# A change to a kernel

A Trainium2 kernel in raw Bass. Each change is traced through the code before it is run; then its result is given, and at the end why.

## The inputs

From the reference program:

~~~python
D_MODEL = 1024
BATCH = 1
SEQ = 512
DEPTH = 1
N_HEADS = 8
HEAD_DIM = 64
ATTN_WIDTH = N_HEADS * HEAD_DIM
IDX_HEADS = 4
IDX_DIM = 64
TOPK_MAX = 256
Q_BLOCK = 128
POOL_WINDOWS = (2, 4, 8, 16)
POOL_GROUPS = 4
POOL_GROUP_DIM = 128
POOL_WIDTH = POOL_GROUPS * POOL_GROUP_DIM
D_FF = 2816
CONV_WIDTH = 3
EPS = 1e-6
N_MOD = 6
IN_SIZES = (ATTN_WIDTH, ATTN_WIDTH, ATTN_WIDTH,
            IDX_HEADS * IDX_DIM, IDX_DIM, IDX_HEADS,
            POOL_WIDTH,
            D_MODEL, D_MODEL)
IN_TOTAL = sum(IN_SIZES)
kernel_name = "hybrid_dsa_pool_convffn_block"
_drawn_inputs = setup_inputs
def setup_inputs(seed: int = 0) -> dict:
    key = jax.random.key(seed)
    ks = jax.random.split(key, 20)
    f = jnp.float32
    D = D_MODEL
    nrm = lambda k, shape, fan: jax.random.normal(k, shape, f) * (fan ** -0.5)
    return {
        "x": jax.random.normal(ks[0], (BATCH, SEQ, D), f),
        "c": jax.random.normal(ks[1], (BATCH, D), f),
        "w_ada": nrm(ks[2], (DEPTH, D, N_MOD * D), D) * 0.5,
        "b_ada": jax.random.normal(ks[3], (DEPTH, N_MOD * D), f) * 0.02,
        "norm1_g": 1.0 + 0.05 * jax.random.normal(ks[4], (DEPTH, D), f),
        "w_in": nrm(ks[5], (DEPTH, D, IN_TOTAL), D),
        "q_norm_g": 1.0 + 0.05 * jax.random.normal(ks[6], (DEPTH, HEAD_DIM), f),
        "k_norm_g": 1.0 + 0.05 * jax.random.normal(ks[7], (DEPTH, HEAD_DIM), f),
        "w_attn_br": nrm(ks[8], (DEPTH, ATTN_WIDTH, D), ATTN_WIDTH),
        "w_pool_grp": nrm(ks[9], (DEPTH, POOL_GROUPS, POOL_GROUP_DIM, POOL_GROUP_DIM), POOL_GROUP_DIM),
        "pool_scale": 1.0 + 0.1 * jax.random.normal(ks[10], (DEPTH, POOL_WIDTH), f),
        "w_pool_br": nrm(ks[11], (DEPTH, POOL_WIDTH, D), POOL_WIDTH),
        "w_out": nrm(ks[12], (DEPTH, D, D), D),
        "norm2_g": 1.0 + 0.05 * jax.random.normal(ks[13], (DEPTH, D), f),
        "w_up": nrm(ks[14], (DEPTH, D, 2 * D_FF), D),
        "conv_w": nrm(ks[15], (DEPTH, CONV_WIDTH, 2 * D_FF), CONV_WIDTH),
        "conv_b": jax.random.normal(ks[16], (DEPTH, 2 * D_FF), f) * 0.02,
        "w_down": nrm(ks[17], (DEPTH, D_FF, D), D_FF),
    }
def setup_inputs(seed=0):
    import zlib
    import numpy as np
    out = dict(_drawn_inputs(seed))
    spreads = {}
    factors = {'norm1_g': 3.005,
     'q_norm_g': 8.0,
     'k_norm_g': 8.0,
     'pool_scale': 3.569,
     'norm2_g': 3.736,
     'conv_b': 8.0}
    for name, (base, spread) in spreads.items():
        noise = np.random.default_rng([zlib.crc32(name.encode()), seed]).standard_normal(out[name].shape)
        drawn = base * np.exp(spread * noise) if base else spread * noise
        out[name] = __import__('jax').numpy.asarray(drawn.astype(out[name].dtype))
    for name, factor in factors.items():
        out[name] = (out[name] * factor).astype(out[name].dtype)
    return out
~~~

## The kernel

This version passes the check below. Parts that the changes do not touch are left out, as marked.

~~~python
from contextlib import ExitStack
import concourse.bass as bass
from concourse import mybir
F32 = mybir.dt.float32
F32R = mybir.dt.float32r
ALU = mybir.AluOpType
ACT = mybir.ActivationFunctionType
AX_X = mybir.AxisListType.X
P = 128
S, D, FF = 512, 1024, 2816
H, HD = 8, 64
IH = 4
TOPK = 128
TAPS = 3
EPS = 1e-6
NT = S // P
KD = D // P
KA = H * HD // P
KF = FF // P
NPAIR = H // 2
# ... lines 21 to 23 left out
C_Q, C_K, C_V, C_QI, C_KI = 0, 512, 1024, 1536, 1792
C_U = C_KI + HD + IH
C_GA, C_GP = C_U + 512, C_U + 512 + D
# ... lines 27 to 31 left out
NSTAGE = 3
NRING = 3
NBANK = 3
def slope(h):
    return 2.0 ** (-8.0 * (h + 1) / H)
def offset(i):
    return i * (i + 1) // 2 * P
NPAIRS = offset(NT)
# ... lines 40 to 46 stand in the diff
    return range(IH * (n - 1), IH * n) if n else ()
# ... lines 48 to 57 stand in the diff
        self.units = []
        self.unit = {}
        self.chunk = {}
        self.bank = []
        self.before = []
        self.drains = []
        self.last_use = []
        self.item_of = []
        self.mods = KD
    def mod(self, j, q):
# ... lines 68 to 70 left out
    def load(self, w, columns, k0, k1, names):
        self.items.append(("w", w, columns, k0, k1))
        for part, name in enumerate(names):
            self.units.append((k1 - k0, part))
            self.item_of.append(len(self.items) - 1)
            if name is not None:
                self.unit[name] = len(self.units) - 1
        self.last_use.append(("unit", len(self.units)))
# ... lines 79 to 85 stand in the diff
            self.chunk[name] = n
            self.drains.append(drain)
    def group(self, g):
        self.units.append((1, g))
        self.item_of.append(None)
        self.unit["mg", g] = len(self.units) - 1
        self.opens((("mg", g), "dve"))
    def pair(self, w, kind, m, c0, nk, drain):
        self.load(w, (c0 + m * P,), 0, nk, [(kind, m), (kind, m + 1)])
        self.opens(((kind, m), drain), ((kind, m + 1), drain))
def schedule():
    s = Schedule()
# ... lines 98 to 138 stand in the diff
    for m in range(KF):
        s.load("up", (m * P, FF + m * P), 0, KD, [("ua", m), ("ub", m)])
# ... lines 141 to 148 left out
def build_layer(nc, x, c, w_ada, b_ada, norm1_g, w_in, q_norm_g, k_norm_g, w_attn_br, w_pool_grp, pool_scale,
                w_pool_br, w_out, norm2_g, w_up, conv_w, conv_b, w_down, out):
    sch = schedule()
    drained_count = []
    so_far = {"act": 0, "dve": 0}
    for who in sch.drains:
# ... lines 155 to 166 left out
    with ExitStack() as ctx:
# ... lines 168 to 179 left out
        ident = place("ident", [P, P], F32)
# ... lines 181 to 186 left out
        mod = place("mod", [P, 6 * KD], F32)
        gs = place("gs", [P, 2, KD], F32)
        invn = place("invn", [P, PAD], F32)
        stat = place("stat", [P, 3, NT * 2 * H], F32)
        tstat = place("tstat", [P, 4, NT], F32)
        alibi = place("alibi", [P, NT * H], F32)
# ... lines 193 to 199 left out
        hT = place("hT", [P, 2, KD, S], F32R)
# ... lines 201 to 203 left out
        def arena(name, shape, dt, kb):
            return place(name, shape, dt, base + int(kb * K1))
# ... lines 206 to 210 left out
        ada_first = [[place(f"ada{q}_{j}", [P, 2, D], F32,
                            hT_at + n * 8 * K1 if n < 4 else base + (36, 44, 52, 64)[n - 4] * K1)
                      for j, n in enumerate((2 * q, 2 * q + 1))] for q in range(KD // 2)]
        qT = arena("qT", [P, 2, KA, S], F32R, 0)
# ... lines 215 to 233 stand in the diff
        pmean = [arena(f"pmean{n}", [P, S], F32, 72.25 + 2 * n) for n in range(2)]
        pooled = [arena(f"pooled{n}", [P, 2, S], F32R, (103, 80)[n]) for n in range(2)]
        mix = arena("mix", [P, 2, KA, S], F32R, 48)
        ypool = arena("ypool", [P, KD, S], F32, 64)
        pT = arena("pT", [P, 2, 2, S], F32R, 80)
        logit = arena("logit", [P, 2, S], F32, 93)
        prob = arena("prob", [P, 2, S], F32, 97)
        macc = arena("macc", [P, D], F32, 103)
# ... lines 242 to 252 stand in the diff
        ost = arena("ost", [P, 2, NT, P], F32, 96)
        banks = [ctx.enter_context(nc.psum_tensor(f"bank{n}", [P, S], F32)) for n in range(8)]
        SC, PT, OB = banks[3:5], banks[5:7], banks[7]
        HEADS = (OB, banks[2])
        def sem(name):
            return ctx.enter_context(nc.semaphore(name))
# ... lines 259 to 261 left out
        ada_last_in = [sem(f"ada_last_in{q}") for q in range(KD // 2)]
# ... lines 263 to 267 left out
        high = sem("high")
        low = sem("low")
        used = sem("used")
        drained = {"act": sem("drained_act"), "dve": sem("drained_dve")}
# ... lines 272 to 286 left out
        mod_first = sem("mod_first")
        mod_row = sem("mod_row")
        mod_turn = sem("mod_turn")
        mod_col = sem("mod_col")
        mod_ok = sem("mod_ok")
# ... lines 292 to 295 left out
        sq_used = sem("sq_used")
        qk_mean = sem("qk_mean")
        qk_root = sem("qk_root")
        qk_inv = sem("qk_inv")
        kroot_ok = sem("kroot_ok")
        kroot_t = sem("kroot_t")
# ... lines 302 to 318 left out
        p_ok = sem("p_ok")
# ... lines 320 to 332 left out
        pair_lo = sem("pair_lo")
        m_ok = sem("m_ok")
        m_hi = sem("m_hi")
        m_lo = sem("m_lo")
# ... lines 337 to 348 left out
            def did(self, ins, signal=None):
                signal = self.step if signal is None else signal
                self.n[id(signal)] = self.n.get(id(signal), 0) + 1
                ins.then_inc(signal, 1)
                self.last = (signal, self.n[id(signal)])
                return self.last
# ... lines 355 to 357 left out
        def bank(name):
            return banks[sch.bank[sch.chunk[name]]]
# ... lines 360 to 364 left out
        def await_bank(eng, name):
            before = sch.before[sch.chunk[name]]
            if before is not None:
                who, n = drained_count[before]
                eng.wait_ge(drained[who], n)
        landed = []
        slot_total = [0] * NSTAGE
        for n, item in enumerate(sch.items):
# ... lines 373 to 391 left out
        def _(sp):
# ... lines 393 to 416 left out
            def load_last(q):
                sp.dma_start(ada_last[q][:, :, :], ada[:, 2 * q:2 * q + 2, 5 * D:6 * D]
                             ).then_inc(ada_last_in[q], 16)
# ... lines 420 to 427 left out
            for r, src in ((V_Q, q_norm_g), (V_K, k_norm_g)):
                for half in range(2):
                    sp.dma_start(rows[r:r + 1, 0, half * HD:(half + 1) * HD], src).then_inc(rows_in, 16)
            load_first(1, 0)
            taps = conv_w[0].rearrange("j (m p) -> (j m) p", p=P)
            sp.dma_start(rows[:, 1, :], taps[0:P, :]).then_inc(rows_in, 16)
            sp.dma_start(rows[0:TAPS * 2 * KF - P, 2, :], taps[P:TAPS * 2 * KF, :]).then_inc(rows_in, 16)
            sp.dma_start(rows[TAPS * 2 * KF - P:(TAPS + 1) * 2 * KF - P, 2, :],
                         conv_b[0].rearrange("(m p) -> m p", p=P)).then_inc(rows_in, 16)
            sp.dma_start(wgrp[:, :, :], w_pool_grp[0].rearrange("g c d -> c g d")).then_inc(wgrp_in, 16)
            for q in range(1, KD // 2):
                for j in range(2):
# ... lines 440 to 453 stand in the diff
                sp.dma_start(out_v[:, :, m * P:(m + 1) * P], ost[:, m % 2, :, :]).then_inc(stored[m % 2], 16)
            for n in range(2):
                sp.wait_ge(stored[n], 16 * (KD // 2))
        @block.gpsimd
        def _(pool):
            pool.memset(ident[:, :], 0.0).then_inc(consts, 1)
            pool.memset(cap[:, :], -TAKEN_BELOW).then_inc(consts, 1)
# ... lines 461 to 488 left out
            def window_sums(g):
# ... lines 490 to 496 left out
                while have < WINDOWS[g]:
# ... lines 498 to 508 left out
                    src, have = dst, 2 * have
            def pooled_low(g):
                pool.wait_ge(p_hi, g + 1)
                pool.tensor_tensor(pooled[g % 2][:, 1, :], pmean[g % 2][:, :], pooled[g % 2][:, 0, :].bitcast(F32),
                                   ALU.subtract).then_inc(p_lo, 1)
            def k_low(m):
                pool.wait_ge(k_hi, m + 1)
                pool.tensor_tensor(kT[:, 1, m, :], knorm[:, m % 2, :], kT[:, 0, m, :].bitcast(F32),
                                   ALU.subtract).then_inc(k_lo, 1)
            def through(name):
                low_parts(sch.unit[name] + 1)
            def mod_rows(j, q):
# ... lines 521 to 527 stand in the diff
                    row = stage[:, item % NSTAGE, r * D:(r + 1) * D]
                    c_k = csil[:, k:k + 1].to_broadcast([P, D])
                    pool.wait_ge(mod_sum, KD * (j - 1) + k)
                    if k == 0:
                        pool.tensor_tensor(macc[:, :], row, c_k, ALU.mult).then_inc(mod_sum, 1)
                    else:
                        pool.tensor_tensor(row, row, c_k, ALU.mult).then_inc(mod_term, 1)
                        pool.wait_ge(mod_term, k)
# ... lines 536 to 563 stand in the diff
            me = Progress(act, act_step)
            made = [0]
            def high_parts(upto):
                while made[0] < min(upto, len(sch.units)):
# ... lines 568 to 570 left out
                    else:
                        await_item(act, sch.item_of[n])
# ... lines 573 to 577 left out
            def chunk(name):
                await_chunk(act, name)
                high_parts(sch.unit[name] + 1 + NRING)
# ... lines 581 to 626 left out
            def squared(n, name):
                if n >= 2:
                    act.wait_ge(sq_used, n - 1)
                me.did(act.activation(sq[:, n % 2, :], bank(name)[:, :], ACT.Square), sq_ok)
# ... lines 631 to 638 left out
            def v_high(m):
                act.wait_ge(v_t, m + 1)
                me.did(act.activation(vS[:, :, 0, 2 * m:2 * m + 2, :],
                                      PT[m % 2][:, :].rearrange("p (t h d) -> p t h d", t=NT, h=2), ACT.Copy), v_hi)
            def v_raw(m):
                chunk(("v", m))
                if m >= 2:
                    act.wait_ge(v_t, m - 1)
                me.did(act.activation(vraw[:, m % 2, :], bank(("v", m))[:, :], ACT.Copy), drained["act"])
            def mixed(g):
                name = ("mg", g)
                chunk(name)
                me.did(act.activation(mix[:, 0, g, :], bank(name)[:, :], ACT.Copy,
                                      scale=vec[:, V_POOL + g:V_POOL + g + 1]), part_hi)
            def k_spread(m):
# ... lines 654 to 663 stand in the diff
                me.did(act.activation(kT[:, 0, m, :], knorm[:, m % 2, :], ACT.Copy), k_hi)
            def u_raw(g):
                chunk(("u", g))
                if g >= 2:
                    act.wait_ge(p_ok, g - 1)
                me.did(act.activation(u[g % 2][:, PAD:PAD + S], bank(("u", g))[:, :], ACT.Copy), drained["act"])
            def pooled_high(g):
                act.wait_ge(p_ok, g + 1)
# ... lines 672 to 709 stand in the diff
                n = (i + 1) * P
# ... lines 711 to 714 left out
                me.did(act.activation(logit[:, t % 2, 0:n], dsel[:, offset(i):offset(i + 1)], ACT.Copy,
                                      scale=alibi[:, i * H + h:i * H + h + 1]), linear)
# ... lines 717 to 725 stand in the diff
                    act.wait_ge(pv_ok, 2 * NT * (m + 1))
                    me.did(act.activation(qT[:, 0, m, :], HEADS[m % 2][:, :], ACT.Copy), pair_hi)
# ... lines 728 to 739 left out
                if 2 <= t < STEPS + 2:
                    n = (step_of(t - 2)[1] + 1) * P
                    act.wait_ge(prob_t, t - 1)
                    if t == 2:
                        act.wait_ge(k_lo, KA)
                    if t >= 4:
# ... lines 746 to 771 stand in the diff
                if m >= 2:
# ... lines 773 to 775 left out
                    me.did(act.activation(tstat[:, 2, 0:1], ones[:, 0:1], ACT.Sqrt))
# ... lines 777 to 785 stand in the diff
                me.did(act.activation(y[:, m % 2, :], bank((kind, m))[:, :], ACT.Identity,
                                      bias=conv[:, TAPS * 2 * KF + col:TAPS * 2 * KF + col + 1],
                                      scale=conv[:, (TAPS - 1) * 2 * KF + col:(TAPS - 1) * 2 * KF + col + 1]), y_tap)
# ... lines 789 to 811 left out
        def _(dve):
# ... lines 813 to 824 left out
            def mod_row_of(j, k):
                q, r = divmod(k, 2)
                if j == 1:
# ... lines 828 to 833 stand in the diff
                        await_item(dve, item)
                    row = stage[:, item % NSTAGE, r * D:(r + 1) * D]
# ... lines 836 to 839 left out
                else:
                    dve.wait_ge(mod_sum, KD * (j - 1) + k)
                    me.did(dve.scalar_tensor_tensor(out=macc[:, :], in0=row, scalar=csil[:, k:k + 1],
                                                    in1=macc[:, :], op0=ALU.mult, op1=ALU.add), mod_sum)
            def mod_rows(j, q):
# ... lines 845 to 853 stand in the diff
                me.did(dve.tensor_tensor(mod[:, j * KD:(j + 1) * KD], src,
                                         vec[:, V_ADA + j * KD:V_ADA + (j + 1) * KD], ALU.add), mod_ok)
# ... lines 856 to 947 left out
            def v_low(m):
                dve.wait_ge(v_hi, m + 1)
                low_of(vS[:, :, 1, 2 * m:2 * m + 2, :], PT[m % 2][:, :].rearrange("p (t h d) -> p t h d", t=NT, h=2),
                       vS[:, :, 0, 2 * m:2 * m + 2, :], v_lo)
            def mixed(g):
                dve.wait_ge(part_hi, 4 + KA + g + 1)
                me.did(dve.scalar_tensor_tensor(out=mix[:, 1, g, :], in0=bank(("mg", g))[:, :],
                                                scalar=vec[:, V_POOL + g:V_POOL + g + 1], in1=mix[:, 0, g, :].bitcast(F32),
                                                op0=ALU.mult, op1=ALU.subtract), drained["dve"])
# ... lines 957 to 970 left out
            def k_normed(m):
                dve.wait_ge(kroot_t, m + 1)
# ... lines 973 to 980 left out
            top_rounds(2)
# ... lines 982 to 998 stand in the diff
                me.did(dve.tensor_scalar(dsel[:, offset(i):offset(i + 1)], row_of(work, i), TAKEN_BELOW, BIG,
                                         ALU.is_gt, ALU.mult))
            me.settle()
# ... lines 1002 to 1017 stand in the diff
                    n = (i + 1) * P
# ... lines 1019 to 1033 left out
                if 2 <= t < STEPS + 2:
                    n = (step_of(t - 2)[1] + 1) * P
                    dve.wait_ge(pt_hi, t - 1)
                    low_of(pT[:, t % 2, 1, 0:n], PT[t % 2][:, 0:n], pT[:, t % 2, 0, 0:n], pt_lo)
                if t >= 11 and t % (2 * NT) == 3:
# ... lines 1039 to 1046 stand in the diff
                    await_chunk(dve, name)
                    dve.wait_ge(drained["act"], drained_count[sch.chunk["gp", m]][1])
                    me.did(dve.scalar_tensor_tensor(out=ypool[:, m, :], in0=ypool[:, m, :], scalar=1.0,
                                                    in1=bank(name)[:, :], op0=ALU.add, op1=ALU.mult),
                           drained["dve"])
# ... lines 1052 to 1057 left out
            for m in range(KD):
                if m % 2 == 0:
                    mod_rows(3, m // 2)
                await_chunk(dve, ("ab", m))
# ... lines 1062 to 1068 stand in the diff
                if m:
                    merged_low(m - 1)
            merged_low(KD - 1)
            mod_vector(3)
            for m in range(KD):
                if m % 2 == 0:
                    mod_rows(4, m // 2)
                await_chunk(dve, ("wo", m))
                me.did(dve.scalar_tensor_tensor(out=xT[:, m, :], in0=bank(("wo", m))[:, :],
                                                scalar=mod[:, 2 * KD + m:2 * KD + m + 1], in1=xT[:, m, :],
                                                op0=ALU.mult, op1=ALU.add), drained["dve"])
# ... lines 1080 to 1086 left out
            def first_taps(kind, m, y):
                col = m if kind == "ua" else KF + m
                dve.wait_ge(y_tap, 2 * m + (1 if kind == "ua" else 2))
                for back in (1, 2):
# ... lines 1091 to 1093 left out
                    me.did(dve.scalar_tensor_tensor(out=y[:, m % 2, back:], in0=bank((kind, m))[:, 0:S - back],
                                                    scalar=w, in1=y[:, m % 2, back:], op0=ALU.mult, op1=ALU.add),
                           drained["dve"] if back == 2 else None)
# ... lines 1097 to 1099 left out
            for m in range(KF):
                first_taps("ua", m, ya)
                if m:
                    gu_low(m - 1)
                first_taps("ub", m, yb)
# ... lines 1105 to 1111 stand in the diff
                await_chunk(dve, ("dn", m))
                me.did(dve.scalar_tensor_tensor(out=xT[:, m, :], in0=bank(("dn", m))[:, :],
                                                scalar=mod[:, 5 * KD + m:5 * KD + m + 1], in1=xT[:, m, :],
                                                op0=ALU.mult, op1=ALU.add), drained["dve"])
        @block.tensor
        def _(pe):
            def high_products(n, out_bank, rhs, k0=0, first=True, ks=None):
                hi = unit_split(n, 0)
                pe.wait_ge(high, n + 1)
                for k in ks or range(sch.units[n][0]):
                    for part in range(2):
                        pe.matmul(out_bank[:, :], hi[:, k, :], rhs[:, part, k0 + k, :],
                                  start=first and k == 0 and part == 0, stop=False)
            def low_products(n, out_bank, rhs, k0=0, last=True, ks=None):
                nk = sch.units[n][0]
                lo = unit_split(n, 1)
                pe.wait_ge(low, n + 1)
                for k in ks or range(nk):
                    mm = pe.matmul(out_bank[:, :], lo[:, k, :], rhs[:, 0, k0 + k, :], start=False,
                                   stop=last and k == nk - 1)
                    if k == nk - 1:
                        mm.then_inc(used, 1)
            def product(name, rhs):
                await_bank(pe, name)
                high_products(sch.unit[name], bank(name), rhs)
                low_products(sch.unit[name], bank(name), rhs)
# ... lines 1138 to 1165 left out
            def spread_roots(which):
                pe.wait_ge(diag_ok, NT * (which + 1))
                for t in range(NT):
                    mm = pe.matmul(SC[0][:, t * P:(t + 1) * P], ones[:, :], diag[:, t, :], start=True, stop=True)
                mm.then_inc(root_b, 1)
            def row_products(q, rows_q, out_banks):
                for k in (2 * q, 2 * q + 1):
                    for half in range(2):
                        mm = pe.matmul(out_banks[half][0:1, :], csil[:, k:k + 1],
                                       rows_q[:, k % 2, half * S:(half + 1) * S], start=k == 0, stop=k == KD - 1)
                if q == KD // 2 - 1:
                    mm.then_inc(mod_first, 1)
            def row_turn(row, out_bank, n):
                pe.wait_ge(mod_row, 2 * n)
                for k in range(KD):
                    mm = pe.matmul(out_bank[:, k:k + 1], row[:, k * P:(k + 1) * P], ones[0:1, 0:1],
                                   start=True, stop=True)
                mm.then_inc(mod_turn, 1)
# ... lines 1184 to 1227 left out
            def squares(n):
                pe.wait_ge(sq_ok, n + 1)
                if n == 0:
                    pe.wait_ge(wi_ok, 1)
                for t in range(NT):
                    mm = pe.matmul(OB[:, t * 2 * H + 2 * n:t * 2 * H + 2 * n + 2], sq[:, n % 2, t * P:(t + 1) * P],
                                   halves[:, :], start=True, stop=True)
                mm.then_inc(sq_used, 1)
# ... lines 1236 to 1248 left out
            def v_turn(m):
                pe.wait_ge(drained["act"], drained_count[sch.chunk["v", m]][1])
                if m >= 2:
                    pe.wait_ge(v_lo, m - 1)
                for t in range(NT):
                    mm = pe.transpose(PT[m % 2][:, t * P:(t + 1) * P], vraw[:, m % 2, t * P:(t + 1) * P], ident[:, :])
                mm.then_inc(v_t, 1)
            def k_turn(m):
                pe.wait_ge(kroot_ok, m + 1)
# ... lines 1258 to 1264 stand in the diff
                product(("mg", g), pooled[g % 2][:, :, :].rearrange("p a (k n) -> p a k n", k=1))
            product(("u", 0), hT)
# ... lines 1267 to 1291 stand in the diff
                    h, i = step_of(t)
                    r = slice((h % 2) * HD, (h % 2 + 1) * HD)
                    if t % (2 * NT) == 0:
                        pe.wait_ge(k_lo, h // 2 + 1)
                    if t < 2:
                        pe.wait_ge(kn_ok, KA)
                    else:
                        pe.wait_ge(logit_ok, t - 1)
                    for a, b in THREE:
                        mm = pe.matmul(SC[t % 2][:, 0:(i + 1) * P], qT[r, a, h // 2, i * P:(i + 1) * P],
                                       kT[r, b, h // 2, 0:(i + 1) * P], start=(a, b) == (0, 0), stop=a == 1)
                    mm.then_inc(score, 1)
                if 2 <= t < STEPS + 2:
# ... lines 1305 to 1308 left out
                    for j in range(i + 1):
                        mm = pe.transpose(PT[t % 2][:, j * P:(j + 1) * P], prob[:, t % 2, j * P:(j + 1) * P],
                                          ident[:, :])
                    mm.then_inc(prob_t, 1)
                if filler(t):
                    name, part = filler(t)
                    if part == "high":
                        await_bank(pe, name)
                    (high_products if part == "high" else low_products)(
                        sch.unit[name], bank(name), mix if name[0] == "pb" else hT)
                if 3 <= t < STEPS + 3:
                    h, i = step_of(t - 3)
                    pe.wait_ge(pt_lo, t - 2)
# ... lines 1322 to 1328 stand in the diff
                    for j in range(i + 1):
                        for a, b in THREE:
                            v = vS[:, j, a, 2 * pair:2 * pair + 2, :].rearrange("p h d -> p (h d)")
                            mm = pe.matmul(HEADS[pair % 2][0:m, i * P:(i + 1) * P], v[:, 0:m],
# ... lines 1333 to 1378 stand in the diff
                    pe.wait_ge(out_ok, m - 1)
                for t in range(NT):
                    mm = pe.transpose(PT[m % 2][:, t * P:(t + 1) * P], xT[:, m, t * P:(t + 1) * P], ident[:, :])
                mm.then_inc(out_t, 1)
# ... lines 1383 to 1400 left out
def kernel(**inputs):
# ... lines 1402 to 1407 left out
    for name in _INS:
        a = _np.ascontiguousarray(inputs[name])
        arrays[f"in_{name}_dram"] = a
        args.append(nc.dram_tensor(f"in_{name}_dram", a.shape, _mybir.dt.from_np(a.dtype), kind="ExternalInput").ap())
    for i, (shape, dtype) in enumerate(_OUTS):
        dt = _mybir.dt.from_np(_np.dtype(dtype))
        args.append(nc.dram_tensor(f"out_{i}_dram", shape, dt, kind="ExternalOutput").ap())
# ... lines 1415 to 1418 left out
~~~

## The check

Each version is built for the chip and then run in the instruction-level simulator with its race detector on. The run must end, and the outputs must be finite and agree with the reference within bounds. A version can fail by a data race, a semaphore race, a deadlock, NaN or inf, wrong values, a read of memory that it has not written, or a refusal by the build. The simulator fills memory that was never written with NaN and refuses most reads of bytes that still belong to an earlier tile.

## Change 1, to the kernel above

~~~diff
--- before.py
+++ after.py
@@ -40,7 +40,8 @@
 STEPS = NT * H
 SLOTS = STEPS + 4
 ORDER = (0, 3, 1, 2)
-FILLERS = (("gp", 0), ("gp", 1), ("pb", 0), ("gp", 2), ("pb", 1), ("gp", 3), ("pb", 2), ("pb", 3))
+FILLERS = tuple((kind, m + n) for kind, m in (("gp", 2), ("pb", 0), ("gp", 4), ("pb", 2), ("gp", 6), ("pb", 4),
+                                              ("pb", 6), ("ga", 0), ("ga", 2)) for n in range(2))
 MC, WC = 480, NT * 2 * H
 ROW_LOADS = 11
 def index_steps(n):
@@ -48,10 +49,7 @@
 def step_of(t):
     return t // NT ^ 1, ORDER[t % NT]
 def filler(t):
-    if t >= STEPS:
-        return ("ga", (t - STEPS) // 2), "low" if t % 2 else "high"
-    kind, p = FILLERS[t // 4]
-    return (kind, 2 * p + t // 2 % 2), "low" if t % 2 else "high"
+    return FILLERS[t // 2], "low" if t % 2 else "high"
 class Schedule:
     def __init__(self):
         self.items = []
@@ -79,7 +77,7 @@
     def opens(self, *named):
         for name, drain in named:
             n = len(self.chunk)
-            banks = NBANK - 1 if name[0] in ("gp", "pb") or name in (("mg", NT - 1), ("ga", 0), ("ga", 1)) else NBANK
+            banks = NBANK - 1 if name in FILLERS else NBANK
             b = (self.bank[-1] + 1) % banks if n else 0
             self.before.append(max((k for k in range(n) if self.bank[k] == b), default=None))
             self.bank.append(b)
@@ -98,41 +96,38 @@
     s.pair("in", "qi", 0, C_QI, KD, "dve")
     s.load("in", (C_KI,), 0, KD, [("kw", 0)])
     s.opens((("kw", 0), "dve"))
-    for kind, c0 in (("q", C_Q), ("u", C_U), ("k", C_K)):
+    for kind, c0 in (("q", C_Q), ("u", C_U), ("v", C_V)):
         for m in range(0, KA, 2):
             s.pair("in", kind, m, c0, KD, "dve" if kind == "q" else "act")
-    for m in range(KA):
-        if m % 2 == 0:
-            s.items.append(("w", "in", (C_V + m * P,), 0, KD))
-            s.last_use.append(None)
-            staged = len(s.items) - 1
-        s.units.append((KD, m % 2))
-        s.item_of.append(staged)
-        s.unit["v", m] = len(s.units) - 1
-        s.opens((("v", m), "act"))
-        if m % 2:
-            s.last_use[staged] = ("unit", len(s.units))
-        if m:
-            s.group(m - 1)
-    for n, (kind, p) in enumerate(FILLERS):
-        if kind == "gp":
-            s.items.append(("w", "in", (C_GP + 2 * p * P,), 0, KD))
-            for half in range(2):
-                s.units.append((KD, half))
-                s.item_of.append(len(s.items) - 1)
-                s.unit["gp", 2 * p + half] = len(s.units) - 1
-                s.opens((("gp", 2 * p + half), "act"))
-                if n == 0 and half == 0:
-                    s.group(NT - 1)
-            s.last_use.append(("unit", len(s.units)))
+    for kind, c0, n in (("k", C_K, KA), ("gp", C_GP, 2)):
+        for m in range(n):
+            if m % 2 == 0:
+                s.items.append(("w", "in", (c0 + m * P,), 0, KD))
+                s.last_use.append(None)
+            s.units.append((KD, m % 2))
+            s.item_of.append(len(s.items) - 1)
+            s.unit[kind, m] = len(s.units) - 1
+            s.opens(((kind, m), "act"))
+            if m % 2:
+                s.last_use[-1] = ("unit", len(s.units))
+            if (kind, m) != ("gp", 1):
+                if kind == "gp":
+                    s.group(KA - 1)
+                elif m < KA - 1:
+                    s.group(m)
+    columns = {"gp": C_GP, "ga": C_GA, "pb": 0, "ab": 0}
+    for n, (kind, m) in enumerate(FILLERS[::2]):
+        if kind == "pb":
+            s.pair("pb", "pb", m, 0, KA, "dve")
         else:
-            s.pair("pb", "pb", 2 * p, 0, KA, "dve")
+            s.pair("in", kind, m, columns[kind], KD, "act")
         if n % 2:
             s.mod(2, n // 2)
     for p in range(KD // 2):
-        s.pair("in", "ga", 2 * p, C_GA, KD, "act")
+        s.pair("ab", "ab", 2 * p, 0, KA, "dve")
         s.mod(3, p)
-        s.pair("ab", "ab", 2 * p, 0, KA, "dve")
+        if 2 * p + 4 < KD:
+            s.pair("in", "ga", 2 * p + 4, C_GA, KD, "act")
     for p in range(KD // 2):
         s.pair("out", "wo", 2 * p, 0, KD, "dve")
         s.mod(4, p)
@@ -215,19 +210,19 @@
         kT = arena("kT", [P, 2, KA, S], F32R, 16)
         vS = arena("vS", [P, NT, 2, H, HD], F32R, 32)
         kraw = arena("kraw", [P, KA, S], F32, 24)
-        sq = arena("sq", [P, 2, S], F32, 56)
+        sq = arena("sq", [P, 2, S], F32, 84)
         dist = arena("dist", [P, S], F32, 78)
         wgrp = arena("wgrp", [P, KA, P], F32, 62)
         qiT = arena("qiT", [P, 2, 2, S], F32R, 64)
         kiT = arena("kiT", [P, 2, S], F32R, 72)
         vraw = arena("vraw", [P, 2, S], F32, 93)
-        wiT = arena("wiT", [P, S], F32, 84)
-        cap = arena("cap", [P, P], F32, 86.5)
+        wiT = arena("wiT", [P, S], F32, 97)
+        cap = arena("cap", [P, P], F32, 60)
         dsel = arena("dsel", [P, NPAIRS], F32, 88)
         iscore = arena("iscore", [P, NPAIRS - P], F32, 93)
         work = arena("work", [P, NPAIRS - P], F32, 97.5)
         relu = arena("relu", [P, 2, S], F32, 102)
-        kroot = arena("kroot", [P, 2, S], F32, 64)
+        kroot = arena("kroot", [P, KA, S], F32, 16)
         knorm = arena("knorm", [P, 2, S], F32, 84)
         u = [arena(f"u{n}", [P, PAD + S], F32, 64 + 2.0625 * n) for n in range(2)]
         wsum = [arena(f"wsum{n}", [P, PAD + S], F32, 68.125 + 2.0625 * n) for n in range(2)]
@@ -242,11 +237,10 @@
         nrm = arena("nrm", [P, 2, S], F32, 97)
         diag = arena("diag", [P, NT, P], F32, 101)
         merged = arena("merged", [P, 2, KD, S], F32R, 16)
-        tga = arena("tga", [P, 2, S], F32, 88)
+        tga = arena("tga", [P, 4, S], F32, 48)
         msum = arena("msum", [P, 2, S], F32, 84)
         sq2 = arena("sq2", [P, 2, S], F32, 80)
-        ada_last = [arena(f"ada_last{q}", [P, 2, D], F32, (48, 56, 0, 8)[q]) for q in range(KD // 2)]
-        mrow_last = arena("mrow_last", [1, D], F32, 84)
+        ada_last = [arena(f"ada_last{q}", [P, 2, D], F32, 16 + 8 * q) for q in range(KD // 2)]
         guT = arena("guT", [P, 2, KF, S], F32R, 0)
         ya = arena("ya", [P, 2, S], F32, 88)
         yb = arena("yb", [P, 2, S], F32, 92)
@@ -440,14 +434,10 @@
                     if (q, j) != (1, 0):
                         load_first(q, j)
             for n, item in enumerate(sch.items):
-                if item == ("mod", 3, 1):
-                    sp.wait_ge(used, sch.unit["pb", KD - 1] + 1)
-                    load_last(0)
-                    load_last(1)
-                if item == ("mod", 4, 1):
-                    sp.wait_ge(used, sch.unit["ab", KD - 1] + 1)
-                    load_last(2)
-                    load_last(3)
+                if item[:3] == ("w", "up", (3 * P, FF + 3 * P)):
+                    sp.wait_ge(used, sch.unit["wo", KD - 1] + 1)
+                    for q in range(KD // 2):
+                        load_last(q)
                 load_item(n)
             for m in range(KD):
                 sp.wait_ge(out_ok, m + 1)
@@ -521,7 +511,7 @@
                 item = sch.items.index(("mod", j, q))
                 await_item(pool, item)
                 if q == 0:
-                    pool.wait_ge(used, sch.unit["mg", 2] + 1)
+                    pool.wait_ge(used, sch.unit["mg", KA - 2] + 1)
                     pool.wait_ge(mod_col, j - 1)
                 for r in range(2):
                     k = 2 * q + r
@@ -536,28 +526,28 @@
                         pool.tensor_tensor(macc[:, :], macc[:, :], row, ALU.add).then_inc(mod_sum, 1)
             through(("u", 3))
             window_sums(0)
-            through(("k", 0))
+            through(("v", 0))
             window_sums(1)
             pooled_low(0)
-            through(("k", 1))
+            through(("v", 1))
             window_sums(2)
-            through(("k", 2))
+            through(("v", 2))
             pooled_low(1)
             window_sums(3)
             through(("mg", 1))
+            through(("k", 2))
             pooled_low(2)
+            through(("k", 3))
+            pooled_low(3)
+            through(("gp", 1))
             k_low(0)
-            through(("v", 3))
-            k_low(1)
-            through(("mg", 2))
-            through(("gp", 0))
-            pooled_low(3)
-            k_low(2)
-            k_low(3)
-            for n, (kind, p) in enumerate(FILLERS):
-                through((kind, 2 * p + 1))
-                if n % 2:
-                    mod_rows(2, n // 2)
+            through(("gp", 2))
+            for m in range(1, KA):
+                k_low(m)
+            for n, name in enumerate(FILLERS):
+                through(name)
+                if n % 4 == 3:
+                    mod_rows(2, n // 4)
             low_parts(len(sch.units))
         @block.scalar
         def _(act):
@@ -654,10 +644,7 @@
                 src = stat[:, 2, :].rearrange("p (t h) -> p t h", h=2 * H)[:, :, H + 2 * m:H + 2 * m + 2]
                 if m == 0:
                     act.wait_ge(qk_inv, 1)
-                    act.wait_ge(p_ok, KA)
-                if m >= 2:
-                    act.wait_ge(kroot_t, m - 1)
-                me.did(act.activation(kroot[:, m % 2, :].rearrange("p (t h d) -> p t h d", t=NT, h=2),
+                me.did(act.activation(kroot[:, m, :].rearrange("p (t h d) -> p t h d", t=NT, h=2),
                                       src.unsqueeze(3).to_broadcast([P, NT, 2, HD]), ACT.Copy), kroot_ok)
             def k_high(m):
                 act.wait_ge(kn_ok, m + 1)
@@ -672,38 +659,46 @@
                 if g >= 2:
                     act.wait_ge(used, sch.unit["mg", g - 2] + 1)
                 me.did(act.activation(pooled[g % 2][:, 0, :], pmean[g % 2][:, :], ACT.Copy), p_hi)
+            def k_raw(m):
+                chunk(("k", m))
+                squared(KA + m, ("k", m))
+                me.did(act.activation(kraw[:, m, :], bank(("k", m))[:, :], ACT.Copy), drained["act"])
+            def pool_gate(m):
+                chunk(("gp", m))
+                me.did(act.activation(ypool[:, m, :], bank(("gp", m))[:, :], ACT.Tanh, scale=0.5), drained["act"])
             u_raw(0)
             u_raw(1)
             pooled_high(0)
             u_raw(2)
             u_raw(3)
             pooled_high(1)
-            for m in range(KA):
-                chunk(("k", m))
-                squared(KA + m, ("k", m))
-                me.did(act.activation(kraw[:, m, :], bank(("k", m))[:, :], ACT.Copy), drained["act"])
             v_raw(0)
+            v_raw(1)
+            v_high(0)
+            v_raw(2)
+            v_high(1)
+            v_raw(3)
+            v_high(2)
+            k_raw(0)
+            v_high(3)
+            mixed(0)
+            pooled_high(2)
+            k_raw(1)
+            mixed(1)
+            pooled_high(3)
+            k_raw(2)
+            mixed(2)
+            k_raw(3)
             act.wait_ge(qk_mean, 1)
             me.did(act.activation(stat[:, 1, :], stat[:, 0, :], ACT.Sqrt), qk_root)
-            v_raw(1)
-            mixed(0)
-            k_spread(0)
-            k_spread(1)
-            pooled_high(2)
-            v_raw(2)
+            for m in range(KA):
+                k_spread(m)
+            pool_gate(0)
+            mixed(KA - 1)
             k_high(0)
-            v_high(0)
             k_high(1)
-            mixed(1)
-            pooled_high(3)
-            k_spread(2)
-            v_raw(3)
-            v_high(1)
+            pool_gate(1)
             k_high(2)
-            k_spread(3)
-            mixed(2)
-            v_high(2)
-            v_high(3)
             k_high(3)
             def alibi_terms(t):
                 h, i = step_of(t)
@@ -717,9 +712,11 @@
             alibi_terms(0)
             def gate(n):
                 chunk(("ga", n))
-                if n >= 2:
-                    act.wait_ge(m_ok, n - 1)
-                me.did(act.activation(tga[:, n % 2, :], bank(("ga", n))[:, :], ACT.Tanh, scale=0.5), drained["act"])
+                if n == 0:
+                    act.wait_ge(used, sch.unit["pb", KD - 1] + 1)
+                if n >= 4:
+                    act.wait_ge(m_ok, n - 3)
+                me.did(act.activation(tga[:, n % 4, :], bank(("ga", n))[:, :], ACT.Tanh, scale=0.5), drained["act"])
             for t in range(SLOTS):
                 if t >= 11 and t % (2 * NT) == 3:
                     m = t // (2 * NT) - 1
@@ -746,26 +743,24 @@
                         act.wait_ge(pv_ok, t - 3)
                     me.did(act.activation(pT[:, t % 2, 0, 0:n], PT[t % 2][:, 0:n], ACT.Copy), pt_hi)
                 if t and filler(t - 1)[1] == "low":
-                    name = filler(t - 1)[0]
-                    chunk(name)
-                    if name[0] == "gp":
-                        me.did(act.activation(ypool[:, name[1], :], bank(name)[:, :], ACT.Tanh, scale=0.5),
-                               drained["act"])
-                    if name[0] == "ga":
-                        gate(name[1])
-                if t == 2:
-                    mixed(KA - 1)
-            gate(1)
+                    kind, m = filler(t - 1)[0]
+                    if kind == "gp":
+                        pool_gate(m)
+                    if kind == "ga":
+                        gate(m)
+                    if kind == "pb":
+                        chunk((kind, m))
+            gate(3)
             def merged_high(m):
                 act.wait_ge(m_ok, m + 1)
                 me.did(act.activation(merged[:, 0, m, :], msum[:, m % 2, :], ACT.Copy, scale=0.5), m_hi)
             for m in range(0, KD, 2):
-                if m:
-                    gate(m)
-                    gate(m + 1)
                 for n in (m, m + 1):
                     chunk(("ab", n))
                     merged_high(n)
+                if m + 4 < KD:
+                    gate(m + 4)
+                    gate(m + 5)
             for m in range(KD):
                 chunk(("wo", m))
                 await_drained(act, ("wo", m))
@@ -777,9 +772,6 @@
             act.wait_ge(mean_ok, 2)
             me.did(act.activation(tstat[:, 2, :], tstat[:, 1, :], ACT.Sqrt), root_ok)
             h_high(1, 3)
-            for half, row_bank in enumerate((SC[1], PT[1])):
-                act.wait_ge(mod_first, 2)
-                me.did(act.activation(mrow_last[:, half * S:(half + 1) * S], row_bank[0:1, :], ACT.Copy), mod_row)
             def last_tap(kind, m, y):
                 col = m if kind == "ua" else KF + m
                 chunk((kind, m))
@@ -828,6 +820,10 @@
                     if r == 0:
                         dve.wait_ge(ada_in[q][j], 16)
                     row = ada_first[q][j][:, r, :]
+                elif j == 5:
+                    if r == 0:
+                        dve.wait_ge(ada_last_in[q], 16)
+                    row = ada_last[q][:, r, :]
                 else:
                     item = sch.items.index(("mod", j, q))
                     if r == 0:
@@ -845,9 +841,9 @@
                 mod_row_of(j, 2 * q)
                 mod_row_of(j, 2 * q + 1)
             def mod_vector(j):
-                if j in (0, 5):
-                    dve.wait_ge(mod_turn, 1 if j == 0 else 2)
-                    src = (banks[2] if j == 0 else PT[0])[:, 0:KD]
+                if j == 0:
+                    dve.wait_ge(mod_turn, 1)
+                    src = banks[2][:, 0:KD]
                 else:
                     dve.wait_ge(mod_col, j)
                     src = (OB if j == 1 else PT[0])[:, MC:MC + KD]
@@ -982,17 +978,13 @@
             pool_mean(2)
             top_rounds(2)
             pool_mean(3)
-            top_rounds(4)
-            dve.wait_ge(sq_used, 2 * KA)
-            me.did(dve.tensor_scalar(stat[:, 0, :], OB[:, 0:NT * 2 * H], 1.0 / HD, EPS, ALU.mult, ALU.add), qk_mean)
-            top_rounds(1)
-            dve.wait_ge(qk_root, 1)
-            me.did(dve.reciprocal(stat[:, 2, :], stat[:, 1, :]), qk_inv)
-            for h in range(H):
-                me.did(dve.tensor_scalar(alibi[:, :].rearrange("p (t h) -> p h t", h=H)[:, h, :],
-                                         stat[:, 1, :].rearrange("p (t h) -> p h t", h=2 * H)[:, h, :],
-                                         -slope(h), None, ALU.mult))
-            mixed(0)
+            for m in range(3):
+                top_rounds(1)
+                v_low(m)
+            v_low(3)
+            for m in range(2):
+                top_rounds(1)
+                mixed(m)
             top_rounds(TOPK // 8 - rounds[0])
             me.settle()
             for i in range(1, NT):
@@ -1002,16 +994,20 @@
             for i in range(1, NT):
                 me.did(dve.tensor_tensor(dsel[:, offset(i):offset(i + 1)], dsel[:, offset(i):offset(i + 1)],
                                          dist[:, (NT - 1 - i) * P:S], ALU.add), sel_ok)
+            mixed(2)
+            dve.wait_ge(sq_used, 2 * KA)
+            me.did(dve.tensor_scalar(stat[:, 0, :], OB[:, 0:NT * 2 * H], 1.0 / HD, EPS, ALU.mult, ALU.add), qk_mean)
+            dve.wait_ge(qk_root, 1)
+            me.did(dve.reciprocal(stat[:, 2, :], stat[:, 1, :]), qk_inv)
+            for h in range(H):
+                me.did(dve.tensor_scalar(alibi[:, :].rearrange("p (t h) -> p h t", h=H)[:, h, :],
+                                         stat[:, 1, :].rearrange("p (t h) -> p h t", h=2 * H)[:, h, :],
+                                         -slope(h), None, ALU.mult))
             k_normed(0)
             k_normed(1)
-            v_low(0)
-            mixed(1)
-            v_low(1)
+            mixed(KA - 1)
             k_normed(2)
-            mixed(2)
-            v_low(2)
             k_normed(3)
-            v_low(3)
             for t in range(SLOTS):
                 if t < STEPS:
                     h, i = step_of(t)
@@ -1039,8 +1035,6 @@
                     m = t // (2 * NT) - 1
                     dve.wait_ge(pair_hi, m + 1)
                     low_of(qT[:, 1, m, :], HEADS[m % 2][:, :], qT[:, 0, m, :], pair_lo)
-                if t == 2:
-                    mixed(KA - 1)
                 if t and filler(t - 1)[1] == "low" and filler(t - 1)[0][0] == "pb":
                     name = filler(t - 1)[0]
                     m = name[1]
@@ -1062,7 +1056,7 @@
                 dve.wait_ge(drained["act"], drained_count[sch.chunk["ga", m]][1])
                 if m >= 2:
                     dve.wait_ge(m_lo, m - 1)
-                me.did(dve.scalar_tensor_tensor(out=msum[:, m % 2, :], in0=tga[:, m % 2, :], scalar=1.0,
+                me.did(dve.scalar_tensor_tensor(out=msum[:, m % 2, :], in0=tga[:, m % 4, :], scalar=1.0,
                                                 in1=bank(("ab", m))[:, :], op0=ALU.add, op1=ALU.mult), drained["dve"])
                 me.settle()
                 me.did(dve.tensor_tensor(msum[:, m % 2, :], msum[:, m % 2, :], ypool[:, m, :], ALU.add), m_ok)
@@ -1105,7 +1099,9 @@
                 dve.wait_ge(silu_ok, m + 1)
                 me.settle()
                 me.did(dve.tensor_tensor(ya[:, m % 2, :], ya[:, m % 2, :], yb[:, m % 2, :], ALU.mult), g_ok)
-                if m == 2:
+                if 4 <= m < 4 + KD // 2:
+                    mod_rows(5, (m - 1) % (KD // 2))
+                if m == 4 + KD // 2:
                     mod_vector(5)
             gu_low(KF - 1)
             for m in range(KD):
@@ -1258,7 +1254,7 @@
                 if m >= 2:
                     pe.wait_ge(kn_ok, m - 1)
                 for t in range(NT):
-                    mm = pe.transpose(SC[m % 2][:, t * P:(t + 1) * P], kroot[:, m % 2, t * P:(t + 1) * P], ident[:, :])
+                    mm = pe.transpose(SC[m % 2][:, t * P:(t + 1) * P], kroot[:, m, t * P:(t + 1) * P], ident[:, :])
                 mm.then_inc(kroot_t, 1)
             def group(g):
                 pe.wait_ge(p_lo, g + 1)
@@ -1267,25 +1263,27 @@
             squares(KA - 1)
             for g in range(1, KA):
                 product(("u", g), hT)
-            for m in range(KA):
+            product(("v", 0), hT)
+            for m in range(1, KA):
+                product(("v", m), hT)
+                v_turn(m - 1)
+            product(("k", 0), hT)
+            v_turn(KA - 1)
+            for m in range(1, KA):
+                group(m - 1)
                 product(("k", m), hT)
-                if m:
-                    squares(KA + m - 1)
-            product(("v", 0), hT)
+                squares(KA + m - 1)
+            await_bank(pe, ("gp", 0))
+            high_products(sch.unit["gp", 0], bank(("gp", 0)), hT)
             squares(2 * KA - 1)
-            product(("v", 1), hT)
-            group(0)
-            product(("v", 2), hT)
+            low_products(sch.unit["gp", 0], bank(("gp", 0)), hT)
+            group(KA - 1)
+            await_bank(pe, ("gp", 1))
+            high_products(sch.unit["gp", 1], bank(("gp", 1)), hT)
             k_turn(0)
             k_turn(1)
-            v_turn(0)
-            group(1)
-            product(("v", 3), hT)
-            v_turn(1)
+            low_products(sch.unit["gp", 1], bank(("gp", 1)), hT)
             k_turn(2)
-            group(2)
-            v_turn(2)
-            v_turn(3)
             k_turn(3)
             for t in range(SLOTS):
                 if t < STEPS:
@@ -1322,7 +1320,7 @@
                     pair, m = h // 2, P if h % 2 else HD
                     if (t - 3) % (2 * NT) == 0:
                         if pair == 1:
-                            who, n = drained_count[max(k for k in range(sch.chunk["gp", 0]) if sch.bank[k] == 2)]
+                            who, n = drained_count[max(k for k in range(sch.chunk[FILLERS[0]]) if sch.bank[k] == 2)]
                             pe.wait_ge(drained[who], n)
                         if pair > 1:
                             pe.wait_ge(pair_lo, pair - 1)
@@ -1333,46 +1331,49 @@
                                            pT[:, (t - 1) % 2, b, j * P:(j + 1) * P],
                                            start=j == 0 and (a, b) == (0, 0), stop=j == i and a == 1)
                     mm.then_inc(pv_ok, 1)
-                if t == 1:
-                    group(KA - 1)
             mod_columns(2)
+            pe.wait_ge(pair_lo, NPAIR)
             for m in range(0, KD, 2):
                 for n in (m, m + 1):
-                    if m:
+                    product(("ab", n), qT)
+                if m + 4 < KD:
+                    for n in (m + 4, m + 5):
                         product(("ga", n), hT)
-                if m == 0:
-                    pe.wait_ge(pair_lo, NPAIR)
-                for n in (m, m + 1):
-                    product(("ab", n), qT)
             def token_squares(m):
                 pe.wait_ge(x2_sq, m + 1)
                 for t in range(NT):
                     mm = pe.matmul(OB[:, m * NT + t:m * NT + t + 1], sq2[:, m % 2, t * P:(t + 1) * P], ones[:, 0:1],
                                    start=True, stop=True)
                 mm.then_inc(x2_sum, 1)
+            def keep_clock(n):
+                for _ in range(n):
+                    pe.matmul(PT[1][:, :], merged[:, 0, 0, 0:P], merged[:, 0, 1, :], start=True, stop=True)
+            first = ("wo", 0)
+            await_bank(pe, first)
+            for ks in (range(KD - 1), range(KD - 1, KD)):
+                pe.wait_ge(m_lo, ks.stop)
+                high_products(sch.unit[first], bank(first), merged, ks=ks)
+                low_products(sch.unit[first], bank(first), merged, ks=ks)
             mod_columns(3)
-            pe.wait_ge(m_lo, KD)
             for m in range(KD):
-                product(("wo", m), merged)
+                if m:
+                    product(("wo", m), merged)
                 if m:
                     token_squares(m - 1)
             mod_columns(4)
-            for q in range(KD // 2):
-                pe.wait_ge(ada_last_in[q], 16)
-                row_products(q, ada_last[q], (SC[1], PT[1]))
-                if q == 0:
-                    token_squares(KD - 1)
-                if q == 2:
-                    spread_roots(1)
+            keep_clock(6)
+            token_squares(KD - 1)
+            keep_clock(12)
+            spread_roots(1)
+            keep_clock(6)
             for m in range(KF):
                 if m == 0:
                     first_products((("ua", 0), ("ub", 0)), 1)
                 else:
                     product(("ua", m), hT)
                     product(("ub", m), hT)
-                if m == 1:
-                    pe.wait_ge(mod_ok, 5)
-                    row_turn(mrow_last, PT[0], 2)
+                if m == 4 + KD // 2:
+                    mod_columns(5)
             def out_turn(m):
                 pe.wait_ge(drained["dve"], drained_count[sch.chunk["dn", m]][1])
                 if m >= 2:
~~~

### Trace

1. Hunks, in order.
- `FILLERS`, `filler`, `opens`, `schedule`: filler list of 18 names; k after v; gp 0 and 1 before the slots; ga 0..3 inside them.
- Arena: `sq` to 84, `wiT` to 97, `cap` to 60, `kroot` to 16 with KA slots, `tga` to 48 with four slots, `ada_last` to 16 + 8q, `mrow_last` removed.
- SP: four `load_last` calls before the item `up` 3, behind one wait on `used`.
- Pool: reordered `through`, `pooled_low`, `k_low`; mod rows of 2 every fourth filler.
- ACT: new `k_raw`, `pool_gate`; v before k; `gate` uses n % 4; the `mrow_last` copies are removed.
- DVE: `ada_last` branch in `mod_row_of`; `v_low` and `mixed` moved into the top rounds; `mod_rows(5, ...)` at m = 4..7, `mod_vector(5)` at m = 8.
- PE: new order; wo 0 split over ks; `keep_clock`; `row_products` on `ada_last` removed; `mod_columns(5)` at m = 8.

2. Fillers: STEPS = 32, SLOTS = 36, and 9 pairs times 2 give 18 names. `filler(35)` reads index 17, so the table fits. The last name is ga 3, gated after the loop by `gate(3)`.

3. Unit order is k0, mg0, k1, mg1, k2, mg2, k3, gp0, mg3, gp1. PE runs k0, group 0, k1, group 1, k2, group 2, k3, gp0, group 3, gp1: the same order. Does the Pool stall it? `group(2)` needs p_lo 3; `pooled_low(2)` follows `through(("k", 2))`, whose product PE issues before `group(2)`. `pooled_low(2)` needs `pooled_high(2)`, which ACT issues after `mixed(0)`, and PE has done group 0 by then. No cycle shows.

4. Banks for the tail: with three in rotation, mg0, k1, mg1, k2, mg2, k3, gp0, mg3, gp1 take b, b+1, b+2 and round again. mg3 follows mg2, which DVE drains in `mixed(2)`. That call precedes the wait for `sq_used` 8, and squares(7) does not depend on mg3. gp0 follows k2, drained by ACT. This order can proceed.

5. `kroot` covers 16 to 24 KiB, the bytes of `kT[:, 0]`. Can `k_high(m)` overwrite `kroot[m]` before the transpose reads it? `k_normed(m)` waits `kroot_t, m + 1`, and `k_high` waits `kn_ok, m + 1`, so the transpose is behind it.

6. `sq` and `knorm` share 84 to 88. DVE waits `sq_used, 2 * KA` before any `k_normed`, so every reader of `sq` is finished. `cap` at 60 lies under `mix[:, 1, 2]`, written by `mixed(2)` after the selection and its `settle`; the visible DVE order covers uses by DVE ahead of the top rounds. `wiT` at 97 to 99 lies under `iscore` and `work`; the lines that read `wiT` and write those two are left out.

7. `ypool[0]` and `ypool[1]` (64 to 68) take the bytes of `u`. `pool_gate(0)` follows `pooled_high(3)` on ACT, which is behind p_ok 4, so the means are complete. `tga` at 48 to 56 is `mix[:, 0]`; `gate(0)` waits `used` past pb 7, whose product reads it last. The reuse wait `m_ok, n - 3` fits four slots.

8. Now `ada_last`. Sizes: [2, 1024] fp32 is 8 KiB, so the four buffers cover 16..24, 24..32, 32..40 and 40..48. `merged` is [2, 8, 512] in four-byte elements, 32 KiB at 16, the same range. SP writes after `sp.wait_ge(used, sch.unit["wo", KD - 1] + 1)`, which is the low product of wo 7. Does any read of `merged` come later? PE after wo 7 issues `mod_columns(4)` and then `keep_clock(6)`, `keep_clock(12)`, `keep_clock(6)`, each of which runs `pe.matmul(PT[1][:, :], merged[:, 0, 0, 0:P], merged[:, 0, 1, :], ...)`.
These read `merged[:, 0, 0]` (first 512 bytes at 16 KiB) and `merged[:, 0, 1]` (18 to 20 KiB), both inside `ada_last[0]`.

9. Could another wait hold the DMA? The items before `up` 3 are wo 6, mod 4 3, up 0, up 1, up 2. With three stage slots, up 2 replaces mod 4 3, consumed by DVE, and up 1 replaces wo 6, split by ACT and Pool. None of these uses lies behind the `keep_clock` matmuls, and `load_last` prints no wait of its own. On the other side, `keep_clock` waits on nothing and PE no longer waits on `ada_last_in`. So a DMA write and 24 PE matmul reads of the same bytes are unordered. PE order makes the matmuls later than the `used` increment, which is exactly the wrong direction. The Trainium skill's big-picture page calls unsynchronised concurrent access to the same memory a real hazard.

10. A second overlap: `guT` is [2, 22, 512] at 0, so part 0 covers 0..44 and part 1 starts at 44 KiB. `guT[:, 1, 0]` is 44..46, inside `ada_last[3]` (40..48), and `guT[:, 1, 1]` is 46..48. `gu_low(0)` is called at m = 1, while DVE first waits `ada_last_in` at m = 4. That write and the DMA into `ada_last[3]` have no order, and one of them destroys the other's data.

11. `mod_rows(5, (m - 1) % (KD // 2))`: m = 4, 5, 6, 7 give q = 3, 0, 1, 2. The first row is therefore k = 6. The accumulating branch, `dve.wait_ge(mod_sum, KD * (j - 1) + k)`, asks for 32 + 6 = 38. Vectors 1 to 4 leave `mod_sum` at 32, and only DVE itself would add the rest. The condition of the other branch is left out; if it is k == 0, as in the Pool's version, DVE waits for ever here, with `mod_columns(5)` and the later up products behind it.

12. Weighing: three faults follow. The race of steps 8 and 9 arises right after wo 7, before the up loop. The `guT` race arises at m = 1. The DVE stall arises at m = 4 and rests on one unseen condition. The first two do not depend on the schedule, because no semaphore connects the accesses. The forecast is a data race on the bytes at 16 KiB, between the `ada_last` load and `keep_clock`; the hang is the alternative if the detector does not report the race.

Verdict before the run: it fails with a data race (chance of passing: 3 in 100).

### Result

The version failed with a data race.

~~~text
RaceCondition: Single-core race (core 0)
READ(merged_119) without proper synchronization with prior op WRITE(ada_last0_123) that updates ada_last_in0 to 16, but this READ only waited on ada_last_in0 >= 0. The prior op is SDMA packets on HWDGE queue of SP (qSPDynamicHW) engines 0,1,2,3,4,5,6,7,8,9,10,11,12,13,14,15 (#73 on engine 0).
Prior Instruction I-250 :  SP DMACopy wait:S[used]>=63 out=[dt.float32@ada_last0_123_set:[[2048, 128], [1024, 2], [1, 1024]]] in=[dt.float32@in_w_ada_dram_set+5120:[[6144, 128], [786432, 2], [1, 1024]]] queue=qSPDynamicHW mode=Copy oob_is_err=True cce_op=AluOpType.bypass single_packet=False ant_dge_precooked=True  update:S[ada_last_in0]+=16
Current Instruction I-5703 :  PE Matmult out=[dt.float32@bank6_set:[[512, 128], [1, 512]]] in=[dt.float32r@merged_119_set+512:[[8192, 128], [1, 512]], dt.float32r@merged_119_set:[[8192, 128], [1, 128]]] start_tensor_calc=True stop_tensor_calc=True tile_size=(128, 128) tile_position=(0, 0) 
~~~

## Trying a fix

Steps 8 and 9 found it: I-5703 is a `keep_clock` matmul into bank6, `PT[1]`, reading `merged_119` at offsets 0 and 512; I-250 loads `ada_last0_123` behind only `used` 63. Separate bytes suffice. The patch also mends steps 10 and 11.

~~~diff
--- before.py
+++ after.py
@@ -241,5 +241,5 @@
         msum = arena("msum", [P, 2, S], F32, 84)
         sq2 = arena("sq2", [P, 2, S], F32, 80)
-        ada_last = [arena(f"ada_last{q}", [P, 2, D], F32, 16 + 8 * q) for q in range(KD // 2)]
+        ada_last = [arena(f"ada_last{q}", [P, 2, D], F32, 8 + 8 * q) for q in range(KD // 2)]
         guT = arena("guT", [P, 2, KF, S], F32R, 0)
         ya = arena("ya", [P, 2, S], F32, 88)
@@ -1100,6 +1100,6 @@
                 me.settle()
                 me.did(dve.tensor_tensor(ya[:, m % 2, :], ya[:, m % 2, :], yb[:, m % 2, :], ALU.mult), g_ok)
-                if 4 <= m < 4 + KD // 2:
-                    mod_rows(5, (m - 1) % (KD // 2))
+                if 3 <= m < 3 + KD // 2:
+                    mod_rows(5, m - 3)
                 if m == 4 + KD // 2:
                     mod_vector(5)
@@ -1348,5 +1348,5 @@
             def keep_clock(n):
                 for _ in range(n):
-                    pe.matmul(PT[1][:, :], merged[:, 0, 0, 0:P], merged[:, 0, 1, :], start=True, stop=True)
+                    pe.matmul(PT[1][:, :], merged[:, 1, 4, 0:P], merged[:, 1, 5, :], start=True, stop=True)
             first = ("wo", 0)
             await_bank(pe, first)
~~~

The loads cover 8 to 40 KiB, `keep_clock` reads 40 to 44, and `guT[:, 1, 0]` starts at 44. Rows run in order at m = 3 to 6, so `ada_last[0]` is read before `guT[:, 0, 4]` is due behind the fifth `g_ok`. The bytes from 8 to 16 held `qT`, last read before wo 7. The left-out `gu` writes and `mod_columns` remain the risk, as does another fault further on. Chance of passing: 77 in 100.

The patched version passed the check.

The run confirms that moving `ada_last` to 8 to 40 KiB, reading `merged` at 40 to 44 and taking the rows in order passes together; no hunk was tested alone, nor was the patched version run on a chip. It cures the reported race without an added wait and gives up no part of the change, though the row work starts one iteration earlier. The forecast rests on left-out `gu` writes. For the reported race alone, another place was SP's wait, raised to ua 0's low product; that would leave the `guT` overlap of step 10 and the row order of step 11 (not run).

## Why change 1 failed

The deciding rule, from the message and the Trainium skill's big-picture page, is that two accesses to the same bytes by independent agents, at least one of them a write, need an order between them; a wait on a count gives none against reads that the other agent issues after the increment that reaches the count. Before the change there were no `keep_clock` matmuls, and the last buffers lay outside `merged`, at 48, 56, 0 and 8 KiB.

On a chip the reads could mix old and new bytes, but no printed line uses that product before `out_turn` overwrites `PT[1]`. The reported pair is therefore likely harmless to values (not run), unlike the `guT` overlap.

The trace in hindsight. Steps 8 and 9 decided it, with the correct pair and bytes. Step 10's overlap holds on the printed shapes. It is absent from the patched version, whose buffers end at 40 KiB, below `guT` part 1, and meet part 0 in chunks 4 to 19 only, while the rows are read at m = 3 to 6. Step 11's order and its wait for 38 against 32 recount correctly, but the stall rests on an unseen condition; the patched version uses `m - 3`. The failing run settles the race only and reached neither later fault; the passing run cannot tell whether either would have been reported. Step 6 left `wiT` open, on left-out lines, and step 10's low write is inferred, as `gu_low` is not printed.

To carry over. When a buffer loaded by DMA is placed over an operand and released by a count of that operand's last product, look for later reads of the same bytes, filler matmuls such as `keep_clock` included, and for writes into the buffer's range before its own reader runs.
